# A change to a kernel

A Trainium2 kernel in raw Bass. Each change is traced through the code before it is run; then its result is given, and at the end why.

## The inputs

From the reference program:

~~~python
D_MODEL = 1024
BATCH = 1
SEQ = 256
DEPTH = 1
MOBA_HEADS = 8
MOBA_HEAD_DIM = 64
MOBA_WIDTH = MOBA_HEADS * MOBA_HEAD_DIM
MOBA_BLOCK = 256
MOBA_TOPK = 3
MOBA_QCHUNK = 16
HGRN_HEADS = 4
HGRN_EXPAND = 128
HGRN_HEAD_DIM = 128
HGRN_WIDTH = HGRN_HEADS * HGRN_EXPAND
HGRN_CHUNK = 64
IN_SIZES = (MOBA_WIDTH, MOBA_WIDTH, MOBA_WIDTH,
            HGRN_WIDTH, HGRN_WIDTH, HGRN_WIDTH, HGRN_WIDTH,
            D_MODEL, D_MODEL)
IN_COLS = sum(IN_SIZES)
PEER_HEADS = 8
PEER_NKEYS = 128
PEER_EXPERTS = PEER_NKEYS * PEER_NKEYS
PEER_KEY_DIM = 128
PEER_HALF = PEER_KEY_DIM // 2
PEER_TOPK = 16
PEER_TOKEN_CHUNK = 512
DEEPNORM_ALPHA = (2.0 * DEPTH) ** 0.25
DEEPNORM_BETA = (8.0 * DEPTH) ** -0.25
LN_EPS = 1e-5
RMS_EPS = 1e-6
kernel_name = "hybrid_moba_hgrn2_peer_deepnorm_adaln"
F32 = jnp.float32
_drawn_inputs = setup_inputs
def setup_inputs(seed: int = 0) -> dict:
    key = jax.random.key(seed)
    ks = jax.random.split(key, 20)
    D, L = D_MODEL, DEPTH
    n = jax.random.normal
    return {
        'x': n(ks[0], (BATCH, SEQ, D), F32),
        'c': n(ks[1], (BATCH, D), F32),
        'w_ada': n(ks[2], (L, D, 6 * D), F32) * (0.5 * D ** -0.5),
        'b_ada': n(ks[3], (L, 6 * D), F32) * 0.01,
        'w_in': n(ks[4], (L, D, IN_COLS), F32) * D ** -0.5,
        'w_branch_a': n(ks[5], (L, MOBA_WIDTH, D), F32) * (MOBA_WIDTH ** -0.5 * DEEPNORM_BETA),
        'w_branch_b': n(ks[6], (L, HGRN_WIDTH, D), F32) * (HGRN_WIDTH ** -0.5 * DEEPNORM_BETA),
        'w_out': n(ks[7], (L, D, D), F32) * (D ** -0.5 * DEEPNORM_BETA),
        'hgrn_lb': 1.0 + 0.1 * n(ks[8], (L + 1, HGRN_WIDTH), F32),
        'hgrn_norm_g': 1.0 + 0.01 * n(ks[9], (L, HGRN_WIDTH), F32),
        'ln1_g': 1.0 + 0.01 * n(ks[10], (L, D), F32),
        'ln1_b': 0.01 * n(ks[11], (L, D), F32),
        'peer_wq': n(ks[12], (L, D, PEER_HEADS * PEER_KEY_DIM), F32) * D ** -0.5,
        'peer_subkeys': n(ks[13], (L, PEER_HEADS, 2, PEER_NKEYS, PEER_HALF), F32) * PEER_HALF ** -0.5,
        'peer_u': n(ks[14], (L, PEER_EXPERTS, D), F32) * D ** -0.5,
        'peer_v': n(ks[15], (L, PEER_EXPERTS, D), F32) * DEEPNORM_BETA,
        'ln2_g': 1.0 + 0.01 * n(ks[16], (L, D), F32),
        'ln2_b': 0.01 * n(ks[17], (L, D), F32),
    }
def setup_inputs(seed=0):
    import zlib
    import numpy as np
    out = dict(_drawn_inputs(seed))
    spreads = {}
    factors = {'b_ada': 5.304,
     'hgrn_lb': 23.841,
     'hgrn_norm_g': 200.0,
     'ln1_g': 66.909,
     'ln1_b': 66.349,
     'ln2_g': 194.414,
     'ln2_b': 188.271,
     'w_branch_a': 2.78}
    for name, (base, spread) in spreads.items():
        noise = np.random.default_rng([zlib.crc32(name.encode()), seed]).standard_normal(out[name].shape)
        drawn = base * np.exp(spread * noise) if base else spread * noise
        out[name] = __import__('jax').numpy.asarray(drawn.astype(out[name].dtype))
    for name, factor in factors.items():
        out[name] = (out[name] * factor).astype(out[name].dtype)
    return out
~~~

## The kernel

This version passes the check below. Parts that the changes do not touch are left out, as marked.

~~~python
from contextlib import ExitStack
import concourse.bass as bass
from concourse import mybir
P = 128
F32 = mybir.dt.float32
F32R = mybir.dt.float32r
U32 = mybir.dt.uint32
I32 = mybir.dt.int32
ALU = mybir.AluOpType
ACT = mybir.ActivationFunctionType
AX = mybir.AxisListType.X
T = 256
TT = T // P
# ... lines 14 to 17 left out
HG = 4
CH = 64
NCH = T // CH
NK = 128
PH = 8
TOPK = 16
# ... lines 24 to 26 left out
NEG = -3.0e38
# ... lines 28 to 31 left out
DVE_EVAC = set(range(HQ, HQ + 2)) | set(range(HGATE, HGATE + 2)) | set(range(BRANCH, WQ))
NG = NK // 2
RING = 4
FIRST = 6
# ... lines 36 to 48 stand in the diff
GT2_ROW, GT2_LOAD, GT2_SUM, GT2_ADD = 60, 70, 72, 112
def ada_tile(t):
    half, k = (t % 2, t // 2) if t < 2 * KC else (2, t - 2 * KC)
# ... lines 52 to 56 left out
    return sum(1 for x in range(b + 1) if (x in DVE_EVAC) == mine)
def ada_at(b):
    first = 0
# ... lines 60 to 67 left out
def layer(nc, xT_d, x_d, c_d, ada1_d, w_ada_d, b_cols_d, b_ada_d, w1_d, ws_d, lb_d, norm_g_d, ln1_g_d, ln1_b_d, ln1_cols_d,
          keys_d, u_d, v_d, ln2_g_d, ln2_b_d, x1_d, gates_d, out_d):
    with ExitStack() as ctx:
        base = nc.sbuf_base + (-nc.sbuf_base) % 64
        def sb(name, at, shape, dt=F32):
            return nc.alloc_sbuf_tensor_at(name, [P] + list(shape), dt, offset=base + 4 * at)
        def sem(name):
            return ctx.enter_context(nc.semaphore(name))
# ... lines 76 to 80 left out
        SM, AR = 16384, 17344
        small_at = [SM]
        def small(name, n, dt=F32):
            at = small_at[0]
            small_at[0] += -(-n // 8) * 8
            assert small_at[0] <= AR
            return sb(name, at, [n], dt)
        ident = small("ident", P)
        iota = small("iota", P)
        c_col = small("c_col", KC)
        c_sig = small("c_sig", KC)
# ... lines 92 to 98 stand in the diff
        lb_col = small("lb_col", HG)
        om_lb = small("om_lb", HG)
        mod1 = small("mod1", 2 * KC)
        b_cols = small("b_cols", 2 * KC)
        mod2 = small("mod2", 2 * KC)
        decay = small("decay", HG * NCH)
        rmax = small("rmax", 2 * TT)
# ... lines 106 to 119 left out
        gsum = small("gsum", TT * PH)
        ginv = small("ginv", TT * PH)
# ... lines 122 to 165 left out
        qpT = sb("qpT", AR + 20480, [PH, T])
        keys = sb("keys", AR + 27648, [PH, 2 * NK])
        R0 = AR + 32768
        s_cut = sb("s_cut", R0 + 256, [2, NK])
        cand = sb("cand", R0 + 512, [TOPK, TOPK])
        c_cut = sb("c_cut", R0 + 768, [TOPK * TOPK])
        eq = sb("eq", R0 + 1024, [2, TOPK, TOPK])
        top_v = sb("top_v", R0 + 1536, [2, TOPK])
# ... lines 174 to 190 stand in the diff
        ln2_g = sb("ln2_g", E0 + 3072, [D])
        ln2_b = sb("ln2_b", E0 + 4096, [D])
        z2 = sb("z2", E0 + 5120, [TT, D])
# ... lines 194 to 199 left out
        pw = [bank("pw0"), bank("pw1")]
        pv = [bank("pv0"), bank("pv1")]
        px = [bank("px0"), bank("px1"), bank("px2"), bank("px3")]
# ... lines 203 to 207 left out
        top_f = pv[0][:, P + TOPK:P + 3 * TOPK].rearrange("p (a k) -> p a k", a=2)
# ... lines 209 to 253 left out
        h2_hi_ready, h2_lo_ready = sem("h2_hi_ready"), sem("h2_lo_ready")
        x1_spilled = sem("x1_spilled")
        out_done = sem("out_done")
# ... lines 257 to 265 stand in the diff
        var2_ready, std2_ready, shift_ready, zn_ready, z2_scaled = (sem(s) for s in (
            "var2_ready", "std2_ready", "shift_ready", "zn_ready", "z2_scaled"))
        z2_ready, out0_done = sem("z2_ready"), sem("out0_done")
        block = ctx.enter_context(nc.Block())
        def piece_src(m):
            if m < UP:
                return ws_d[m // 2][:, (m % 2) * 1024:(m % 2 + 1) * 1024]
            src, r = (u_d, m - UP) if m < VP else (v_d, m - VP)
            return src[r // 2][:, (r % 2) * 1024:(r % 2 + 1) * 1024]
        @block.sync
        def _(sp):
            def load_piece(m):
                if m >= RING:
                    sp.wait_ge(lo_ready, m - RING + 1)
                sp.dma_start(raw[:, m % RING], piece_src(m)).then_inc(raw_landed[m % RING], 16)
# ... lines 281 to 283 left out
            def load_ada1(c):
                s = c % CHUNK_SLOTS
                if c >= CHUNK_SLOTS:
                    sp.wait_ge(part_ready, c - CHUNK_SLOTS + 1)
                if 0 < c < KC - 1:
                    sp.dma_start(ada1[s][:, :, :], ada1_d[c]).then_inc(ada1_landed[s], 16)
                else:
                    sp.dma_start(ada1[s][:, 0:4], ada1_d[c][:, 0:4]).then_inc(ada1_landed[s], 16)
                    sp.dma_start(ada1[s][:, 4:8], ada1_d[c][:, 4:8]).then_inc(ada1_end_landed if c else ada1_head_landed, 16)
            def load_raw1(c):
                s = c % CHUNK_SLOTS
                if c >= CHUNK_SLOTS:
                    sp.wait_ge(lo1_ready, c - CHUNK_SLOTS + 1)
                sp.dma_start(raw1[s][:, :], w1_d[c]).then_inc(raw1_landed[s], 16)
            def load_x(c):
                sp.dma_start(xT[:, c], xT_d[c * P:(c + 1) * P]).then_inc(x_chunk_landed[c], 16)
            def load_ada(t):
                third, k, half = ada_tile(t)
                if t >= ADA_SLOTS:
                    sp.wait_ge(ada_done, t - ADA_SLOTS + 1)
# ... lines 304 to 306 left out
            sp.dma_start(c_col[:, :], c_d).then_inc(c_landed, 16)
            load_ada1(0)
            sp.dma_start(raw1[0][:, 0:FW // 2], w1_d[0][:, 0:FW // 2]).then_inc(raw1_landed[0], 16)
            load_x(0)
            sp.dma_start(raw1[0][:, FW // 2:FW], w1_d[0][:, FW // 2:FW]).then_inc(raw1_head_landed, 16)
# ... lines 312 to 319 left out
            sp.dma_start(norm_g[:, :], norm_g_d.partition_broadcast(P)).then_inc(norm_landed, 16)
            for b in range(FIRST + 2, NA):
# ... lines 322 to 324 left out
                if b == BRANCH + 2:
                    sp.wait_ge(pv_done, HEADS)
                    sp.dma_start(x_nat[:, :, :], x_d.rearrange("(a p) n -> p a n", p=P)).then_inc(x_landed, 16)
                    sp.dma_start(ln_cols[:, :], ln1_cols_d).then_inc(x_landed, 16)
                    sp.wait_ge(o_done, TT)
                    sp.dma_start(gt1[:, :], b_ada_d[0:1, 2 * D:3 * D].rearrange("a n -> (a n)").partition_broadcast(P)) \
                        .then_inc(gt1_bias_landed, 16)
                if b == WQ:
                    sp.wait_ge(keys_cleared, 1)
                    for half in range(2):
                        q = slice(half * DH, (half + 1) * DH)
                        sp.dma_start(keys[q, :, half * NK:(half + 1) * NK], keys_d[q]).then_inc(keys_landed, 16)
# ... lines 337 to 348 stand in the diff
                r = m - VP
                if r >= RING:
                    load_gates(r)
                if GT2_LOAD <= r < GT2_LOAD + 4 * KC and (r - GT2_LOAD) % 4 == 0:
                    k = (r - GT2_LOAD) // 4
                    if k == 0:
                        sp.wait_ge(piece_used, VP + GT2_ROW)
                    if k >= 2:
                        sp.wait_ge(gt2_summed, k - 1)
                    sp.dma_start(ada2[k % 2][:, :], w_ada_d[k * P:(k + 1) * P, 3 * D:4 * D]).then_inc(ada2_landed[k % 2], 16)
            for half in range(2):
                q = slice(half * 512, (half + 1) * 512)
                sp.wait_ge(z2_ready, half + 1)
                sp.dma_start(out_d[P:2 * P, q], z2[:, 1, q]).then_inc(out_done, 16)
            sp.wait_ge(out_done, 32)
        @block.gpsimd
        def _(pool):
            n = [0]
            def link(ins):
                n[0] += 1
                ins.then_inc(pool_chain, 1)
                pool.wait_ge(pool_chain, n[0])
            def split_lo(m):
                pool.wait_ge(hi_ready, m + 1)
                nc.gpsimd.tensor_tensor(w_lo[:, m % RING], raw[:, m % RING], w_hi[:, m % RING].bitcast(F32), ALU.subtract) \
                    .then_inc(lo_ready, 1)
            nc.gpsimd.memset(zero[:, :], 0.0).then_inc(zero_ready, 1)
            nc.gpsimd.memset(ones_pp[:, :], 1.0)
            nc.gpsimd.memset(ones_col[:, :], 1.0).then_inc(consts, 1)
            link(nc.gpsimd.memset(ident[:, :], 0.0))
            nc.gpsimd.affine_select(out=ident[:, :], in_=ident[:, :], compare_op=ALU.not_equal, fill=1.0,
                                    base=0, pattern=[[-1, P]], channel_multiplier=1).then_inc(consts, 1)
            link(nc.gpsimd.iota(dist[:, 0:P].bitcast(I32), pattern=[[-1, P]], base=0, channel_multiplier=1))
            link(nc.gpsimd.iota(dist[:, P:3 * P].bitcast(I32), pattern=[[-1, 2 * P]], base=P, channel_multiplier=1))
            link(nc.gpsimd.tensor_copy(dist[:, :], dist[:, :].bitcast(I32)))
            link(nc.gpsimd.affine_select(out=dist[:, 0:P], in_=dist[:, 0:P], compare_op=ALU.is_ge, fill=FAR,
# ... lines 385 to 391 stand in the diff
            link(nc.gpsimd.memset(scan_m[:, :], 1.0))
            nc.gpsimd.memset(scan_m[:, :].rearrange("p (n c) -> p n c", c=CH)[:, :, 0:1], 0.0).then_inc(consts, 1)
            nc.gpsimd.memset(aT[:, :, :, :], 0.0).then_inc(consts, 1)
            table = gates_d.rearrange("(n i f) o -> n i (f o)", i=P, n=ZERO_DMAS)
            def clear(first, last):
# ... lines 397 to 435 stand in the diff
            pool.dma_start(ln1_g[:, :], ln1_g_d.partition_broadcast(P)).then_inc(x1_back, 16)
            pool.dma_start(ln1_b[:, :], ln1_b_d.partition_broadcast(P)).then_inc(x1_back, 16)
            pool.dma_start(gt2_b[:, :], b_ada_d[0:1, 5 * D:6 * D].rearrange("a n -> (a n)").partition_broadcast(P)) \
# ... lines 439 to 442 left out
            for half in range(2):
# ... lines 444 to 447 left out
                nc.gpsimd.tensor_tensor(z2[:, 0, q], z2[:, 0, q], ln2_b[:, q], ALU.add).then_inc(z2_scaled, 1)
# ... lines 449 to 452 left out
        def _(act):
            def copy(out, in_, **kw):
                return nc.scalar.activation(out, in_, ACT.Copy, **kw)
            def split_hi(m):
# ... lines 457 to 459 left out
                copy(w_hi[:, m % RING], raw[:, m % RING]).then_inc(hi_ready, 1)
            def take_query(r):
                act.wait_ge(piece_used, used(WQ + r))
                copy(qpT[:, 2 * r:2 * r + 2], pw[r % 2][:, :].rearrange("p (c t) -> p c t", c=2)).then_inc(act_took, 1)
# ... lines 464 to 468 left out
            nc.scalar.activation(lb_e[:, :], lb_e[:, :], ACT.Exp).then_inc(lb_e_ready, 1)
            def split_hi1(c):
                act.wait_ge(raw1_landed[c % CHUNK_SLOTS], 16 * (c // CHUNK_SLOTS + 1))
                if c == 0:
                    q = slice(0, FW // 2)
                    copy(hi1[0][:, q], raw1[0][:, q]).then_inc(hi1_ready, 1)
                    act.wait_ge(raw1_head_landed, 16)
                    q = slice(FW // 2, FW)
                    copy(hi1[0][:, q], raw1[0][:, q]).then_inc(hi1_ready, 1)
# ... lines 478 to 480 left out
                copy(hi1[c % 2][:, :], raw1[c % CHUNK_SLOTS][:, :]).then_inc(hi1_ready, 1)
# ... lines 482 to 510 left out
            for e in range(FIRST):
                src = acc_bank(e)
                act.wait_ge(first_done, e + 1)
                r = e % 2
                if e < HQ:
                    nc.scalar.activation(lf[:, r * 512:(r + 1) * 512], src[:, :], ACT.Sigmoid).then_inc(act_took, 1)
                elif e < HI:
                    nc.scalar.activation(qh[:, r * 512:(r + 1) * 512], src[:, :], ACT.Sigmoid).then_inc(sig_done, 1)
                else:
                    copy(vh[:, :, r * 256:(r + 1) * 256], src[:, :].rearrange("p (a n) -> p a n", a=TT)).then_inc(act_took, 1)
            for b in range(FIRST + 2, NA):
# ... lines 522 to 526 left out
                if VA <= e < VA + 2:
                    r = e - VA
                    copy(va[:, :, r * 256:(r + 1) * 256], pw[s][:, :].rearrange("p (a n) -> p a n", a=TT)).then_inc(act_took, 1)
# ... lines 530 to 564 left out
                if b == 15:
                    for t, src in enumerate((pv[1], px[3])):
                        act.wait_ge(kl_done, t + 1)
                        copy(kl_nat[:, t], src[:, :].rearrange("p (h t) -> p h t", h=HG)).then_inc(kl_ready, 1)
                if b == 19:
                    for t, src in enumerate((px[3], pv[0])):
                        act.wait_ge(o_done, t + 1)
                        copy(o_nat[:, t], src[:, :]).then_inc(o_copied, 1)
# ... lines 573 to 582 left out
                if 0 <= h < HEADS:
# ... lines 584 to 586 left out
                    copy(pT[:, :], px[1][:, 0:3 * P]).then_inc(pT_ready, 1)
# ... lines 588 to 590 left out
                for h in range(1, HEADS, 2):
                    if b == h + 15:
                        act.wait_ge(pv_done, h + 1)
                        copy(yaT[:, h // 2], px[2][:, 0:T]).then_inc(ya_copied, 1)
# ... lines 595 to 599 left out
                if b == 22:
                    act.wait_ge(ya_copied, HEADS // 2)
                    copy(y_hi[:, 0:4], yaT[:, :, :]).then_inc(act_hi, 1)
# ... lines 603 to 607 left out
                if BRANCH <= e < BRANCH + 4:
                    r = e - BRANCH
                    act.wait_ge(mix_ready, r + 1)
                    copy(m_hi[:, 2 * r:2 * r + 2], mix[:, :].rearrange("p (c t) -> p c t", c=2)).then_inc(m_hi_ready, 1)
# ... lines 612 to 614 left out
                if e == WOUT + 3:
# ... lines 616 to 623 left out
                    def h2_hi(t, half):
                        q = slice(half * 4, half * 4 + 4)
                        copy(a_hi[:, q, t * P:(t + 1) * P], h2f[:, q, t * P:(t + 1) * P]).then_inc(h2_hi_ready, 1)
# ... lines 627 to 653 left out
            split_hi(UP)
            split_hi(UP + 1)
            split_hi(UP + 2)
            take_query(3)
            split_hi(UP + 3)
            def split_w(v):
                act.wait_ge(w_gated, v + 1)
# ... lines 661 to 682 stand in the diff
            nc.scalar.activation(warm[:, :], ones_col[:, :], ACT.Sqrt)
            for t in range(TT):
                act.wait_ge(var2_ready, t + 1)
# ... lines 686 to 692 left out
        def _(pe):
# ... lines 694 to 772 left out
            def after(b):
# ... lines 774 to 831 left out
                def values(h):
# ... lines 833 to 838 left out
                    nc.tensor.matmul(px[2][o, P:T], va[:, 1, v], pT[:, T:3 * P], start=False, stop=True).then_inc(pv_done, 1)
# ... lines 840 to 865 left out
            for b in range(FIRST, NA):
                for h in range(2):
# ... lines 868 to 883 left out
                    elif b < WOUT:
# ... lines 885 to 888 left out
                        columns_piece(m, (pw, pv)[h][b % 2], act_chunk=HG * h, chunks=HG, cols=2 * P,
                                      x_hi=y_hi, x_lo=y_lo)
                    else:
                        if b == WQ and h == 0:
                            transposed_x1()
# ... lines 894 to 906 stand in the diff
                m = UP + 2 * g + e
                pe.wait_ge(lo_ready, m + 1)
# ... lines 909 to 925 stand in the diff
                q = slice(t * P, (t + 1) * P)
                for x, (l, r) in enumerate(((ws_hi, hi), (ws_hi, lo), (ws_lo, hi))):
                    for half in halves:
                        last = nc.tensor.matmul(px[2 * t + half][:, :], l[:, v % RING, q], r[:, half * 512:(half + 1) * 512],
                                                start=v == 0 and x == 0, stop=v == NK - 1 and x == 2)
                return last
# ... lines 932 to 937 stand in the diff
                    last = v_part(v, t)
                last.then_inc(piece_used, 1)
                if v == GT2_ADD:
                    pe.wait_ge(gt2_summed, KC)
                    for half in range(2):
                        for s in range(2):
                            last = nc.tensor.matmul(pw[half][:, :], ones_pp[:, :], gt2_acc[s][:, half * 512:(half + 1) * 512],
# ... lines 945 to 954 left out
        def _(dve):
            v = nc.vector
            chain = {"n": 0, "at": None}
            def link(ins):
                chain["n"] += 1
                ins.then_inc(dve_chain, 1)
                dve.wait_ge(dve_chain, chain["n"] if chain["at"] is None else chain["at"] + chain["n"])
            def mark(ins, s, value):
                ins.then_inc(s, 1)
                dve.wait_ge(s, value)
            def split_lo(m):
                dve.wait_ge(hi_ready, m + 1)
                v.tensor_tensor(w_lo[:, m % RING], raw[:, m % RING], w_hi[:, m % RING].bitcast(F32), ALU.subtract).then_inc(lo_ready, 1)
            def sum_ada(t):
# ... lines 969 to 974 left out
                if k == 0:
                    ins = v.tensor_scalar(a, ada[:, t % ADA_SLOTS], sc_col[:, k:k + 1], None, ALU.mult)
                else:
                    ins = v.scalar_tensor_tensor(a, ada[:, t % ADA_SLOTS], sc_col[:, k:k + 1], a, ALU.mult, ALU.add)
                ins.then_inc(ada_done, 1)
            def split_lo1(c):
                if c == 0:
                    for h in range(2):
                        q = slice(h * FW // 2, (h + 1) * FW // 2)
                        dve.wait_ge(hi1_ready, h + 1)
                        ins = v.tensor_tensor(lo1[0][:, q], raw1[0][:, q], hi1[0][:, q].bitcast(F32), ALU.subtract)
                    ins.then_inc(lo1_ready, 1)
# ... lines 987 to 992 left out
            def sum_part(c, ks):
# ... lines 994 to 996 left out
                for k in ks:
# ... lines 998 to 1002 left out
                    if k < 2:
                        ins = v.tensor_scalar(a, ada1[s][:, k], sc_col[:, k:k + 1], None, ALU.mult)
                    else:
# ... lines 1006 to 1009 left out
                        ins = v.scalar_tensor_tensor(a, ada1[s][:, k], sc_col[:, k:k + 1], a, ALU.mult, ALU.add)
                    if k < KC - 2:
                        ins.then_inc(sum_chain, 1)
                    if k == KC - 1:
                        ins.then_inc(part_ready, 1)
            def h_lo(c):
                dve.wait_ge(h_hi_ready, c + 1)
                v.tensor_tensor(a_lo[:, c], xT[:, c], a_hi[:, c].bitcast(F32), ALU.subtract).then_inc(h_lo_ready, 1)
# ... lines 1018 to 1044 left out
            for b in range(FIRST, NA):
# ... lines 1046 to 1082 left out
                if b == 8:
# ... lines 1084 to 1087 left out
                    full = [P, HG * NCH, CH]
# ... lines 1089 to 1099 left out
                for n in range(NCH - 1):
                    if b == (16, 17, 17)[n]:
                        dve.wait_ge(ds_done, n + 1)
                        src = (pv[0], pv[1], px[3])[n]
# ... lines 1104 to 1146 left out
                if BRANCH <= e < BRANCH + 4:
# ... lines 1148 to 1154 left out
                    ins = v.tensor_tensor(br_b[:, :], pv[s][:, :], sig_b[:, q].rearrange("p c t -> p (c t)"), ALU.mult)
# ... lines 1156 to 1169 left out
                if WOUT <= e < WQ - 1:
# ... lines 1171 to 1175 left out
                    ins = v.tensor_tensor(x1[:, :, q], pw[s][:, :].rearrange("p (a n) -> p a n", a=TT),
# ... lines 1177 to 1191 left out
                if e == WQ - 1:
                    q = slice(3 * 256, 4 * 256)
                    def tile(t):
                        dve.wait_ge(tile0_done if t == 0 else piece_used, 1 if t == 0 else used(e))
                        ins = v.tensor_tensor(x1[:, t, q], (pw, pv)[t][s][:, 0:256], gt1[:, q], ALU.mult)
# ... lines 1197 to 1203 left out
                        v.tensor_scalar(std[:, t:t + 1], mv[:, 2 * t + 1:2 * t + 2], LN_EPS, None, ALU.add).then_inc(var_ready, 1)
# ... lines 1205 to 1207 left out
                    def h2_lo(t, half):
                        k = slice(half * 4, half * 4 + 4)
                        dve.wait_ge(h2_hi_ready, 2 * t + half + 1)
                        v.tensor_tensor(a_lo[:, k, t * P:(t + 1) * P], h2f[:, k, t * P:(t + 1) * P],
                                        a_hi[:, k, t * P:(t + 1) * P].bitcast(F32), ALU.subtract).then_inc(h2_lo_ready, 1)
# ... lines 1213 to 1224 left out
                    for k in range(4):
                        ins = v.tensor_scalar(h2f[:, k, P:T], px[2][:, k * P:(k + 1) * P],
                                              mod2[:, KC + k:KC + k + 1], mod2[:, k:k + 1], ALU.mult, ALU.add)
                    ins.then_inc(h2f_ready, 1)
# ... lines 1229 to 1234 left out
            iota16 = pv[0][:, 0:TOPK]
            def go(ins):
                chain["n"] += 1
                ins.then_inc(dve_chain, 1)
                return chain["n"]
            def need(c):
                dve.wait_ge(dve_chain, c)
            def scored(i):
                return [px[i // 2 % 4][:, (i % 2) * T + a * P:(i % 2) * T + (a + 1) * P] for a in range(2)]
            def upper_half(i):
                s = scored(i)
                if i % 2 == 0:
                    dve.wait_ge(score_done, i // 2 + 1)
                at["first"] = [go(v.max(top_v[:, a, 0:8], s[a])) for a in range(2)]
                need(at["first"][0])
                v.max_index(top_i[:, 0, 0:8], top_v[:, 0, 0:8], s[0])
                at["cut"] = go(v.match_replace(s_cut[:, 0], top_v[:, 0, 0:8], s[0], NEG))
            def lower_half(i):
                s = scored(i)
                need(at["first"][1])
                v.max_index(top_i[:, 1, 0:8], top_v[:, 1, 0:8], s[1])
                v.match_replace(s_cut[:, 1], top_v[:, 1, 0:8], s[1], NEG).then_inc(score_used, 1)
                need(at["cut"])
                second = go(v.max(top_v[:, 0, 8:16], s_cut[:, 0]))
                need(second)
                v.max_index(top_i[:, 0, 8:16], top_v[:, 0, 8:16], s_cut[:, 0])
            def candidates(i):
                dve.wait_ge(score_used, i + 1)
                second = go(v.max(top_v[:, 1, 8:16], s_cut[:, 1]))
                need(second)
                moved = go(v.tensor_copy(top_b, top_v[:, 1]))
                found = go(v.max_index(top_i[:, 1, 8:16], top_v[:, 1, 8:16], s_cut[:, 1]))
                need(moved)
                at["made"] = go(v.tensor_tensor(cand[:, :, :], top_v[:, 0].unsqueeze(2).broadcast_to([P, TOPK, TOPK]),
                                                top_b.unsqueeze(1).broadcast_to([P, TOPK, TOPK]), ALU.add))
                need(found)
                at["named"] = go(v.tensor_copy(top_f, top_i[:, :, :]))
# ... lines 1272 to 1286 stand in the diff
                need(halves)
# ... lines 1288 to 1364 stand in the diff
                if r + 1 < NK:
                    gate_w(r + 1)
                split_lo(VP + r)
                split_w(r)
                if GT2_SUM <= r < GT2_SUM + 4 * KC and (r - GT2_SUM) % 4 == 0:
# ... lines 1370 to 1372 left out
                    if k < 2:
                        ins = v.tensor_scalar(a[:, :], ada2[k % 2][:, :], sc_col[:, k:k + 1], None, ALU.mult)
                    else:
                        dve.wait_ge(gt2_summed, k - 1)
                        ins = v.scalar_tensor_tensor(a[:, :], ada2[k % 2][:, :], sc_col[:, k:k + 1], a[:, :], ALU.mult, ALU.add)
                    ins.then_inc(gt2_summed, 1)
                if r == GT2_ADD + 4:
                    dve.wait_ge(gt2_done, 1)
                    dve.wait_ge(gt2_bias_landed, 16)
                    for half in range(2):
                        q = slice(half * 512, (half + 1) * 512)
                        ins = v.tensor_tensor(gt2_b[:, q], pw[half][:, :], gt2_b[:, q], ALU.add)
                    ins.then_inc(gt2_added, 1)
# ... lines 1386 to 1402 left out
            def deviation(t):
                link(v.bn_aggr(mv[:, 2 * t:2 * t + 2], bn[:, 12 * t:12 * t + 12]))
                v.tensor_scalar(std[:, t:t + 1], mv[:, 2 * t + 1:2 * t + 2], LN_EPS, None, ALU.add).then_inc(var2_ready, 1)
# ... lines 1406 to 1414 left out
            for half in range(2):
                y, q = px[2 + half], slice(half * 512, (half + 1) * 512)
                link(v.scalar_tensor_tensor(y[:, :], y[:, :], mv[:, 2:3], ln2_g[:, q], ALU.subtract, ALU.mult))
                v.scalar_tensor_tensor(z2[:, 1, q], y[:, :], rstd[:, 1:2], ln2_b[:, q], ALU.mult, ALU.add).then_inc(z2_ready, 1)
def kernel(**inputs):
# ... lines 1420 to 1426 left out
    def rows(w):
# ... lines 1428 to 1440 left out
    arrays = {
# ... lines 1442 to 1445 left out
        "ln1_cols": np.concatenate([y.reshape(KC, P).T for y in (a["ln1_b"][0], a["ln1_g"][0], a["b_ada"][0, 3 * D:4 * D],
                                                                 a["b_ada"][0, 4 * D:5 * D])], axis=1),
        "keys": a["peer_subkeys"][0].transpose(1, 3, 0, 2).reshape(P, PH, NK),
        "u": u, "v": v, "ln2_g": a["ln2_g"][0], "ln2_b": a["ln2_b"][0],
    }
    arrays = {"in_" + k: np.ascontiguousarray(x) for k, x in arrays.items()}
# ... lines 1452 to 1458 stand in the diff
    return r.results[0]["out_0"].reshape(1, T, D)
~~~

## The check

Each version is built for the chip and then run in the instruction-level simulator with its race detector on. The run must end, and the outputs must be finite and agree with the reference within bounds. A version can fail by a data race, a semaphore race, a deadlock, NaN or inf, wrong values, a read of memory that it has not written, or a refusal by the build. The simulator fills memory that was never written with NaN and refuses most reads of bytes that still belong to an earlier tile.

## Change 1, to the kernel above

~~~diff
--- before.py
+++ after.py
@@ -36,13 +36,18 @@
 FW = 256 * FIRST
 UP = 2 * (NA - FIRST)
 VP = UP + NK
-UNITS = TT * PH
-SCORES_AFTER = (7, 12, 17, 22)
-POOL_PIECES = 16
-PER_UNIT = 6
-EXP_AFTER = (6, 20, 32, 44)
+SCORES_AFTER = (4, 8, 11, 14)
+POOL_PIECES = 26
+EXP_AFTER = (12, 36)
+NORMAL_AT = 74
+INDEX_AFTER = 38
+OH = P // 4
+OH_AT = [82 + 11 * n // 8 for n in range(OH)]
+GA_U = OH_AT[0] // 2
 ZERO = 256
-ZERO_DMAS = 32
+ZERO_DMAS = 16
+def taken(g):
+    return sum(1 for p in OH_AT if p // 2 <= g)
 ADA_W, ADA_SLOTS = 1024, 4
 ADA_TILES = 3 * KC
 CHUNK_SLOTS = 3
@@ -92,7 +97,7 @@
         sc_col = small("sc_col", KC)
         ones_col = small("ones_col", 1)
         ones_pp = small("ones_pp", P)
-        token = small("token", TT)
+        token = small("token", 1)
         lb_raw = small("lb_raw", 2 * HG)
         lb_max = small("lb_max", HG)
         lb_e = small("lb_e", 2 * HG)
@@ -174,17 +179,20 @@
         top_i = sb("top_i", R0 + 1568, [2, TOPK], U32)
         pos = sb("pos", R0 + 1632, [TOPK], U32)
         posf = sb("posf", R0 + 1680, [2, TOPK])
-        best = sb("best", R0 + 1712, [UNITS, TOPK])
-        gate = sb("gate", R0 + 1968, [UNITS, TOPK])
-        ij = sb("ij", R0 + 2224, [2, UNITS, TOPK])
-        place = sb("place", R0 + 2736, [UNITS, TOPK], I32)
-        place_f = sb("place_f", R0, [4, TOPK])
+        best = [sb("best0", R0 + 1712, [PH, TOPK]), sb("best1", R0 + 2816, [PH, TOPK])]
+        ij = [sb("ij0", R0 + 1840, [2, PH, TOPK]), sb("ij1", R0 + 2560, [2, PH, TOPK])]
+        gate = [sb("gate0", AR + 126 * T, [PH, TOPK]), sb("gate1", R0 + 2432, [PH, TOPK])]
+        place = sb("place", AR + 127 * T, [PH, TOPK], I32)
+        place_f = sb("place_f", R0 + 2096, [PH, TOPK])
         zero = sb("zero", AR + 35328, [ZERO])
         W = sb("W", AR, [NK, T])
+        oh_i = [sb(f"oh_i{k}", AR + 32768 + 1024 * k, [4, P]) for k in range(2)]
+        oh_j = [sb(f"oh_j{k}", AR + 32768 + 1024 * k + 512, [4, P]) for k in range(2)]
         ws_hi = sb("ws_hi", AR + 32768, [RING, T], F32R)
         ws_lo = sb("ws_lo", AR + 33792, [RING, T], F32R)
-        g_row = sb("g_row", AR + 34816, [RING, T])
-        assert base + 4 * (AR + 34816 + RING * T) <= nc.sbuf_usable_end
+        idx = sb("idx", AR + 34816, [3, P])
+        g_row = sb("g_row", AR + 34816, [RING, P])
+        assert base + 4 * (R0 + 2944) <= nc.sbuf_usable_end
         E0, E_ROWS = AR, 36
         x1_b = sb("x1_b", E0, [TT, D])
         gt2_b = sb("gt2_b", E0 + 2048, [D])
@@ -257,9 +265,12 @@
         score_done, score_used = sem("score_done"), sem("score_used")
         best_ready, gate_exp, gate_ready = sem("best_ready"), sem("gate_exp"), sem("gate_ready")
         zero_ready, zero_landed = sem("zero_ready"), sem("zero_landed")
-        scattered = [sem(f"scattered{t}") for t in range(TT)]
+        idxT_done, idx_ready = sem("idxT_done"), sem("idx_ready")
+        scattered = sem("scattered")
         g_landed = [sem(f"g_landed{s}") for s in range(RING)]
-        u_out, w_gated = sem("u_out"), sem("w_gated")
+        u_out, u_gated, w_gated = sem("u_out"), sem("u_gated"), sem("w_gated")
+        oh_ready, oh_used, g_lower_taken, g_upper_taken = (sem(s) for s in (
+            "oh_ready", "oh_used", "g_lower_taken", "g_upper_taken"))
         wsplit_hi, wsplit_lo = sem("wsplit_hi"), sem("wsplit_lo")
         end_landed, y_done = sem("end_landed"), sem("y_done")
         x1_back = sem("x1_back")
@@ -337,12 +348,12 @@
             def load_gates(r):
                 if r >= RING:
                     sp.wait_ge(w_gated, r - RING + 1)
-                sp.dma_start(g_row[:, r % RING], gates_d[r * P * T:(r + 1) * P * T].rearrange("(i t) o -> i (t o)", i=P)) \
+                sp.dma_start(g_row[:, r % RING], gates_d[r * P * P:(r + 1) * P * P].rearrange("(i t) o -> i (t o)", i=P)) \
                     .then_inc(g_landed[r % RING], 16)
             for m in range(UP, VP + NK):
                 if m == VP:
-                    for t in range(TT):
-                        sp.wait_ge(scattered[t], 16 * PH * TOPK)
+                    sp.wait_ge(scattered, 16 * PH * TOPK)
+                    sp.wait_ge(oh_ready, OH)
                     for r in range(RING):
                         load_gates(r)
                 load_piece(m)
@@ -385,7 +396,7 @@
                                          base=0, pattern=[[-1, P]], channel_multiplier=1))
             nc.gpsimd.affine_select(out=dist[:, P:3 * P], in_=dist[:, P:3 * P], compare_op=ALU.is_ge, fill=FAR,
                                     base=P, pattern=[[-1, 2 * P]], channel_multiplier=1).then_inc(consts, 1)
-            link(nc.gpsimd.iota(token[:, :].bitcast(I32), pattern=[[P, TT]], base=0, channel_multiplier=1))
+            link(nc.gpsimd.iota(token[:, :].bitcast(I32), pattern=[[0, 1]], base=0, channel_multiplier=1))
             nc.gpsimd.tensor_copy(token[:, :], token[:, :].bitcast(I32))
             link(nc.gpsimd.iota(iota[:, :].bitcast(I32), pattern=[[1, P]], base=0, channel_multiplier=0))
             nc.gpsimd.tensor_copy(iota[:, :], iota[:, :].bitcast(I32)).then_inc(consts, 1)
@@ -397,39 +408,35 @@
                 for n in range(first, last):
                     pool.wait_ge(lo_ready, 4 + 46 * n // ZERO_DMAS)
                     pool.dma_start(table[n].rearrange("i (a f) -> i a f", f=ZERO),
-                                   zero[:, :].unsqueeze(1).broadcast_to([P, NK * T // ZERO // ZERO_DMAS, ZERO])) \
+                                   zero[:, :].unsqueeze(1).broadcast_to([P, NK * P // ZERO // ZERO_DMAS, ZERO])) \
                         .then_inc(zero_landed, 16)
             pool.wait_ge(zero_ready, 1)
-            clear(0, 9)
+            clear(0, 5)
             pool.wait_ge(aT_copied, TT)
             nc.gpsimd.affine_select(out=aT[:, :, :, :].rearrange("p a h t -> p (a h) t"),
                                     in_=aT[:, :, :, :].rearrange("p a h t -> p (a h) t"),
                                     compare_op=ALU.is_ge, fill=0.0, base=0,
                                     pattern=[[0, TT * HG], [1, P]], channel_multiplier=-1).then_inc(aT_ready, 1)
-            clear(9, 25)
+            clear(5, 12)
             pool.wait_ge(mod2_done, 1)
             pool.wait_ge(gt1_done, 1)
             nc.gpsimd.memset(keys[:, :, :], 0.0).then_inc(keys_cleared, 1)
-            clear(25, 28)
+            clear(12, 14)
             for t in range(TT):
                 pool.wait_ge(xn_ready[t], 2)
             pool.dma_start(x1_d.rearrange("(a p) n -> p a n", p=P), x1[:, :, :]).then_inc(x1_spilled, 16)
-            clear(28, ZERO_DMAS)
+            clear(14, ZERO_DMAS)
             pool.wait_ge(lo_ready, UP)
             for m in range(UP, UP + POOL_PIECES):
                 split_lo(m)
             pool.wait_ge(zero_landed, 16 * ZERO_DMAS)
-            for c in range(PH // 2):
-                pool.wait_ge(gate_ready, c + 1)
-                for h in range(2):
-                    for t in range(TT):
-                        if 2 * c + h:
-                            pool.wait_ge(scattered[t], 16 * TOPK * (2 * c + h))
-                        i = 4 * c + 2 * t + h
-                        for k in range(TOPK):
-                            nc.gpsimd.indirect_dma_start(gates_d, bass.IndirectOffsetOnAxis(ap=place[:, i, k:k + 1], axis=0),
-                                                         gate[:, i, k:k + 1], None, compute_op=ALU.add) \
-                                .then_inc(scattered[t], 16)
+            pool.wait_ge(gate_ready, 1)
+            for h in range(PH):
+                if h:
+                    pool.wait_ge(scattered, 16 * TOPK * h)
+                for k in range(TOPK):
+                    nc.gpsimd.indirect_dma_start(gates_d, bass.IndirectOffsetOnAxis(ap=place[:, h, k:k + 1], axis=0),
+                                                 gate[0][:, h, k:k + 1], None, compute_op=ALU.add).then_inc(scattered, 16)
             pool.wait_ge(piece_used, VP + E_ROWS)
             pool.wait_ge(x1_spilled, 16)
             pool.dma_start(x1_b[:, :, :], x1_d.rearrange("(a p) n -> p a n", p=P)).then_inc(x1_back, 16)
@@ -661,22 +668,38 @@
                 if v >= RING:
                     act.wait_ge(piece_used, VP + v - RING + 1)
                 copy(ws_hi[:, v % RING], W[:, v]).then_inc(wsplit_hi, 1)
+            def take_upper(n):
+                act.wait_ge(oh_used, n + 1)
+                row, t = OH_AT[n] // 2 * 2, T - 4 * n - 4
+                copy(W[:, row:NK, t:t + 4], px[n % 4][:, :].rearrange("p (t j) -> p j t", t=4)[:, row:NK]) \
+                    .then_inc(g_upper_taken, 1)
             for g in range(NG):
                 if g == 8:
                     act.wait_ge(x1_spilled, 16)
                 if g == NG - 1:
+                    act.wait_ge(scattered, 16 * PH * TOPK)
                     for r in range(RING):
                         split_w(r)
                 split_hi(UP + 2 * g + 4)
+                if g == INDEX_AFTER + 1:
+                    act.wait_ge(idxT_done, 1)
+                    copy(idx[:, :, :], pv[1][:, 0:3 * P].rearrange("p (a t) -> p a t", a=3)).then_inc(idx_ready, 1)
+                if 2 * g in OH_AT:
+                    take_upper(OH_AT.index(2 * g))
                 act.wait_ge(piece_used, UP + 2 * g + 2)
-                nc.scalar.activation(W[:, 2 * g:2 * g + 2], pw[g % 2][:, :].rearrange("p (j t) -> p j t", j=2), ACT.Gelu) \
-                    .then_inc(u_out, 1)
+                src = pw[g % 2][:, :].rearrange("p (j t) -> p j t", j=2)
+                left = T - 4 * taken(g)
+                last = nc.scalar.activation(W[:, 2 * g:2 * g + 2, 0:left], src[:, :, 0:left], ACT.Gelu)
+                if left < T:
+                    last = nc.scalar.activation(src[:, :, left:T], src[:, :, left:T], ACT.Gelu)
+                last.then_inc(u_out, 1)
                 split_hi(UP + 2 * g + 5)
-                for c in range(PH // 2):
-                    if g == EXP_AFTER[c]:
-                        q = slice(4 * c, 4 * c + 4)
-                        act.wait_ge(best_ready, c + 1)
-                        nc.scalar.activation(gate[:, q], gate[:, q], ACT.Exp).then_inc(gate_exp, 1)
+                if 2 * g + 1 in OH_AT:
+                    take_upper(OH_AT.index(2 * g + 1))
+                for t in range(TT):
+                    if g == EXP_AFTER[t]:
+                        act.wait_ge(best_ready, t + 1)
+                        nc.scalar.activation(gate[t][:, :], gate[t][:, :], ACT.Exp).then_inc(gate_exp, 1)
             for v in range(NK - RING):
                 split_hi(VP + v + RING)
                 split_w(v + RING)
@@ -894,13 +917,13 @@
                         columns_piece(m, pw[b % 2][:, h * T:(h + 1) * T], halves=2 if b == WQ and h == 0 else None)
                 after(b)
             def scores(n):
-                c, t = divmod(n, TT)
-                if n < 4:
+                t, c = divmod(n, PH // 2)
+                if t == 0:
                     pe.wait_ge(act_took, evac_count(WQ + c))
                 else:
-                    pe.wait_ge(score_used, 2 * (n - 4) + 2)
+                    pe.wait_ge(score_used, 2 * c + 2)
                 for h in range(2):
-                    last = nc.tensor.matmul(px[n % 4][:, h * T:(h + 1) * T], qpT[:, 2 * c + h, t * P:(t + 1) * P],
+                    last = nc.tensor.matmul(px[c][:, h * T:(h + 1) * T], qpT[:, 2 * c + h, t * P:(t + 1) * P],
                                             keys[:, 2 * c + h], start=True, stop=True)
                 last.then_inc(score_done, 1)
             def u_piece(g, e):
@@ -909,17 +932,37 @@
                 if e == 0:
                     if g < 2:
                         pe.wait_ge(act_took, evac_count(WQ + 2 + g))
+                    elif g - 2 < GA_U:
+                        pe.wait_ge(u_out, g - 1)
                     else:
-                        pe.wait_ge(u_out, g - 1)
+                        pe.wait_ge(u_gated, g - 1 - GA_U)
                 columns_piece(m, pw[g % 2][:, e * T:(e + 1) * T])
+            def transposed():
+                pe.wait_ge(gate_ready, 2)
+                for a, src in enumerate((ij[1][:, 0], ij[1][:, 1], gate[1][:, :, :])):
+                    last = nc.tensor.transpose(pv[1][:, a * P:(a + 1) * P], src.rearrange("p h k -> p (h k)"), ident[:, :])
+                last.then_inc(idxT_done, 1)
+            def one_hots(n):
+                pe.wait_ge(oh_ready, n + 1)
+                if n >= 4:
+                    pe.wait_ge(g_lower_taken, n - 3)
+                    pe.wait_ge(g_upper_taken, n - 3)
+                for y in range(4):
+                    last = nc.tensor.matmul(px[n % 4][:, y * P:(y + 1) * P], oh_i[n % 2][:, y], oh_j[n % 2][:, y],
+                                            start=True, stop=True)
+                last.then_inc(oh_used, 1)
             pe.wait_ge(keys_landed, 32)
             for n in range(4):
                 scores(n)
             for g in range(NG):
                 for e in range(2):
                     u_piece(g, e)
+                    if 2 * g + e in OH_AT:
+                        one_hots(OH_AT.index(2 * g + e))
                 if g in SCORES_AFTER:
                     scores(4 + SCORES_AFTER.index(g))
+                if g == INDEX_AFTER:
+                    transposed()
             def v_part(v, t, halves=(0, 1)):
                 m = VP + v
                 hi, lo = weights(m)
@@ -932,6 +975,8 @@
             def v_ready(v):
                 pe.wait_ge(lo_ready, VP + v + 1)
                 pe.wait_ge(wsplit_lo, v + 1)
+            pe.wait_ge(g_lower_taken, OH)
+            pe.wait_ge(g_upper_taken, OH)
             for v in range(NK - RING):
                 v_ready(v)
                 for t in range(TT):
@@ -1272,15 +1317,15 @@
             def best_eight(i):
                 flat = cand[:, :, :].rearrange("p a b -> p (a b)")
                 need(at["made"])
-                first = go(v.max(best[:, i, 0:8], flat))
+                first = go(v.max(best[i // PH][:, i % PH, 0:8], flat))
                 need(first)
-                v.max_index(pos[:, 0:8], best[:, i, 0:8], flat)
-                at["cut"] = go(v.match_replace(c_cut[:, :], best[:, i, 0:8], flat, NEG))
+                v.max_index(pos[:, 0:8], best[i // PH][:, i % PH, 0:8], flat)
+                at["cut"] = go(v.match_replace(c_cut[:, :], best[i // PH][:, i % PH, 0:8], flat, NEG))
             def next_eight(i):
                 need(at["cut"])
-                second = go(v.max(best[:, i, 8:16], c_cut[:, :]))
+                second = go(v.max(best[i // PH][:, i % PH, 8:16], c_cut[:, :]))
                 need(second)
-                found = go(v.max_index(pos[:, 8:16], best[:, i, 8:16], c_cut[:, :]))
+                found = go(v.max_index(pos[:, 8:16], best[i // PH][:, i % PH, 8:16], c_cut[:, :]))
                 need(found)
                 v.tensor_single_scalar(pos2[:, 0], pos[:, :], 4, op=ALU.logical_shift_right)
                 halves = go(v.tensor_single_scalar(pos2[:, 1], pos[:, :], TOPK - 1, op=ALU.bitwise_and))
@@ -1288,77 +1333,102 @@
                 at["places"] = go(v.tensor_copy(posf[:, :, :], pos2))
             def names(i):
                 need(at["places"])
-                hit = [go(v.tensor_tensor(eq[:, a], posf[:, a].unsqueeze(2).broadcast_to([P, TOPK, TOPK]),
-                                          iota16.unsqueeze(1).broadcast_to([P, TOPK, TOPK]), ALU.is_equal)) for a in range(2)]
+                full = [P, 2, TOPK, TOPK]
+                hit = go(v.tensor_tensor(eq[:, :, :, :], posf[:, :, :].unsqueeze(3).broadcast_to(full),
+                                         iota16.unsqueeze(1).unsqueeze(1).broadcast_to(full), ALU.is_equal))
                 need(at["named"])
-                key = []
-                for a in range(2):
-                    need(hit[a])
-                    key.append(go(v.tensor_tensor(eq[:, a], eq[:, a], top_f[:, a].unsqueeze(1).broadcast_to([P, TOPK, TOPK]),
-                                                  ALU.mult)))
-                for a in range(2):
-                    need(key[a])
-                    at["last"] = go(v.tensor_reduce(ij[:, a, i], eq[:, a], AX, ALU.add))
+                need(hit)
+                key = go(v.tensor_tensor(eq[:, :, :, :], eq[:, :, :, :], top_f.unsqueeze(2).broadcast_to(full), ALU.mult))
+                need(key)
+                at["last"] = go(v.tensor_reduce(ij[i // PH][:, :, i % PH], eq[:, :, :, :], AX, ALU.add))
             at = {}
             steps = (upper_half, lower_half, candidates, best_eight, next_eight, names)
-            def gates(c):
-                q = slice(4 * c, 4 * c + 4)
+            def gates(t):
                 need(at["last"])
-                v.tensor_tensor(gate[:, q], best[:, q], best[:, q, 0:1].broadcast_to([P, 4, TOPK]), ALU.subtract) \
+                v.tensor_tensor(gate[t][:, :, :], best[t][:, :, :], best[t][:, :, 0:1].broadcast_to([P, PH, TOPK]), ALU.subtract) \
                     .then_inc(best_ready, 1)
-                for t in range(TT):
-                    ins = v.tensor_scalar(place_f[:, 2 * t:2 * t + 2], ij[:, 0, 4 * c + 2 * t:4 * c + 2 * t + 2], float(T),
-                                          token[:, t:t + 1], ALU.mult, ALU.add)
-                need(go(ins))
-                v.scalar_tensor_tensor(place[:, q], ij[:, 1, q], float(P * T), place_f[:, :, :], ALU.mult, ALU.add)
-            def normal(c):
-                q = slice(4 * c, 4 * c + 4)
-                dve.wait_ge(gate_exp, c + 1)
-                need(go(v.tensor_reduce(gsum[:, q], gate[:, q], AX, ALU.add)))
+                if t == 0:
+                    need(go(v.tensor_scalar(place_f[:, :, :], ij[0][:, 0], float(P), token[:, 0:1], ALU.mult, ALU.add)))
+                    v.scalar_tensor_tensor(place[:, :, :], ij[0][:, 1], float(P * P), place_f[:, :, :], ALU.mult, ALU.add)
+            def normal(t):
+                q = slice(t * PH, (t + 1) * PH)
+                dve.wait_ge(gate_exp, t + 1)
+                need(go(v.tensor_reduce(gsum[:, q], gate[t][:, :, :], AX, ALU.add)))
                 need(go(v.reciprocal(ginv[:, q], gsum[:, q])))
-                v.tensor_tensor(gate[:, q], gate[:, q], ginv[:, q].unsqueeze(2).broadcast_to([P, 4, TOPK]),
+                v.tensor_tensor(gate[t][:, :, :], gate[t][:, :, :], ginv[:, q].unsqueeze(2).broadcast_to([P, PH, TOPK]),
                                 ALU.mult).then_inc(gate_ready, 1)
+            def one_hots(n):
+                k, t = n % 2, P - 4 * n - 4
+                if n == 0:
+                    dve.wait_ge(idx_ready, 1)
+                if n >= 2:
+                    dve.wait_ge(oh_used, n - 1)
+                v.tensor_tensor(oh_j[k][:, :, :], iota[:, :].unsqueeze(1).broadcast_to([P, 4, P]),
+                                idx[:, 1, t:t + 4].unsqueeze(2).broadcast_to([P, 4, P]), ALU.is_equal)
+                for y in range(4):
+                    last = v.tensor_scalar(oh_i[k][:, y], iota[:, :], idx[:, 0, t + y:t + y + 1], idx[:, 2, t + y:t + y + 1],
+                                           ALU.is_equal, ALU.mult)
+                last.then_inc(oh_ready, 1)
+            def take_lower(n):
+                rows, t = OH_AT[n] // 2 * 2, T - 4 * n - 4
+                dve.wait_ge(g_upper_taken, n + 1)
+                dve.wait_ge(u_out, OH_AT[n] // 2)
+                w = W[:, 0:rows, t:t + 4]
+                v.tensor_tensor(w, px[n % 4][:, :].rearrange("p (t j) -> p j t", t=4)[:, 0:rows], w, ALU.mult) \
+                    .then_inc(g_lower_taken, 1)
+            def gate_u(g):
+                dve.wait_ge(u_out, g + 1)
+                dve.wait_ge(g_upper_taken, taken(g))
+                w = W[:, 2 * g:2 * g + 2, T - 4 * taken(g):T]
+                v.tensor_tensor(w, pw[g % 2][:, :].rearrange("p (j t) -> p j t", j=2)[:, :, T - 4 * taken(g):T], w, ALU.mult) \
+                    .then_inc(u_gated, 1)
             dve.wait_ge(zero_landed, 16 * ZERO_DMAS)
-            for i in range(4):
+            for i in range(PH):
                 for step in steps:
                     step(i)
             gates(0)
-            upper_half(4)
-            lower_half(4)
-            normal(0)
+            upper_half(PH)
+            lower_half(PH)
             dve.wait_ge(lo_ready, UP + POOL_PIECES)
             m = UP + POOL_PIECES
-            for i in range(4, UNITS):
+            for i in range(PH, TT * PH):
                 for n, step in enumerate(steps):
                     split_lo(m)
                     m += 1
-                    if i > 4 or n > 1:
+                    if i > PH or n > 1:
                         step(i)
-                    if i > 4 and i % 4 == 0 and n == 4:
-                        normal(i // 4 - 1)
-                if i % 4 == 3:
-                    gates(i // 4)
-            while m < VP:
-                split_lo(m)
-                m += 1
-                if m == UP + POOL_PIECES + PER_UNIT * (UNITS - 4) + 5:
-                    normal(PH // 2 - 1)
+                    if i == PH and n == 1:
+                        normal(0)
+            gates(1)
             def gate_w(r):
                 dve.wait_ge(g_landed[r % RING], 16 * (r // RING + 1))
                 dve.wait_ge(u_out, r // 2 + 1)
-                v.tensor_tensor(W[:, r], W[:, r], g_row[:, r % RING], ALU.mult).then_inc(w_gated, 1)
+                v.tensor_tensor(W[:, r, 0:P], W[:, r, 0:P], g_row[:, r % RING], ALU.mult).then_inc(w_gated, 1)
             def split_w(r):
                 dve.wait_ge(wsplit_hi, r + 1)
                 if r >= RING:
                     dve.wait_ge(piece_used, VP + r - RING + 1)
                 v.tensor_tensor(ws_lo[:, r % RING], W[:, r], ws_hi[:, r % RING].bitcast(F32), ALU.subtract).then_inc(wsplit_lo, 1)
-            for r in range(RING):
-                gate_w(r)
-            for r in range(2):
-                split_lo(VP + r)
-            for r in range(RING):
-                split_w(r)
-            split_lo(VP + 2)
+            for p in range(m - UP - 3, 2 * NG):
+                split_lo(UP + p + 3)
+                if p == NORMAL_AT:
+                    normal(1)
+                if p == OH_AT[0] - 3:
+                    one_hots(0)
+                    one_hots(1)
+                if p in OH_AT:
+                    n = OH_AT.index(p)
+                    take_lower(n)
+                    if n + 2 < OH:
+                        one_hots(n + 2)
+                if p == 2 * NG - 2:
+                    for r in range(RING):
+                        gate_w(r)
+                if p == 2 * NG - 1:
+                    for r in range(RING):
+                        split_w(r)
+                if p % 2 and p // 2 >= GA_U:
+                    gate_u(p // 2)
             split_lo(VP + 3)
             gate_w(RING)
             for r in range(RING, NK):
@@ -1452,7 +1522,7 @@
     nc = bacc.Bacc("TRN2", target_bir_lowering=False, num_devices=1)
     args = [nc.dram_tensor(k, x.shape, mybir.dt.from_np(x.dtype), kind="ExternalInput").ap() for k, x in arrays.items()]
     args.append(nc.dram_tensor("x1_spill", (T, D), F32).ap())
-    args.append(nc.dram_tensor("gates_spill", (NK * P * T, 1), F32).ap())
+    args.append(nc.dram_tensor("gates_spill", (NK * P * P, 1), F32).ap())
     args.append(nc.dram_tensor("out_0", (T, D), F32, kind="ExternalOutput").ap())
     layer(nc, *args)
     r = run_bass_kernel_spmd(nc, [arrays], core_ids=[0])
~~~

### Trace

1. Hunks in order.
 - Constants: `OH_AT`, `taken`, `GA_U`, 16 zero DMAs, 26 Pool pieces.
 - `token` shrinks to one column.
 - Buffers: `best`, `ij` and `gate` split by tile. `gate[0]` and `place` sit in W rows 126 and 127. New `oh_i`, `oh_j`, `idx`; `g_row` halves.
 - Semaphores: one `scattered`; new `idxT_done`, `idx_ready`, `u_gated`, `oh_ready`, `oh_used`, and the two taken counts.
 - SP: gate rows of P*P, and a wait on `oh_ready`.
 - Pool: clears regrouped, scatter for tile 0 only.
 - ACT: `take_upper`, the idx copy, split Gelu, two Exps.
 - PE: scores tile-major, `transposed`, `one_hots`, px waits.
 - DVE: merged `names`, per-tile gates, one-hots, `take_lower`, `gate_u`, a new tail loop.
 - Host: smaller `gates_spill`.

2. Space from R0 = AR+32768, in floats.
 - best0 1712–1840, ij0 1840–2096, place_f 2096–2224, idx 2048–2432, gate1 2432–2560, ij1 2560–2816 (over `zero`), best1 2816–2944.
 - oh pair 0 is 0–1024, pair 1 is 1024–2048, the same bytes as ws_hi and ws_lo. g_row is 2048–2560.
 - The old end was R0+3072 and the new end is R0+2944, so space shrinks.

3. Does ij1 overwrite `zero` while the clears read it? DVE starts the selection only after `dve.wait_ge(zero_landed, 16 * ZERO_DMAS)`, that is 256, all 16 DMAs. Each clear covers f = 2097152/16/128 = 1024 = 4·256 floats, so the shapes match.

4. Table index: `place` = j·16384 + i·128 + token. `load_gates(r)` reads 16384 elements with i on partitions and t along the row, giving W[i, r, 0:128]. That agrees. Each indirect DMA has 128 distinct tokens, and the 16 choices of one head are distinct experts. Heads are separated by the wait on 256·h, the total of everything issued before, so no accumulate overlaps another on one element.

5. Are `gate[0]` and `place` destroyed early? They occupy columns 0–127 of rows 126 and 127. `take_upper(n)` writes rows up to 127, but at columns 252−4n, never below 128. Gelu at g=63 has left = 256−4·32 = 128 and does touch them; ACT first runs `act.wait_ge(scattered, 16 * PH * TOPK)`. Whether an omitted buffer lives there at the first write is not printed. W also covers qpT (rows 80–87) and keys (108–115); their last reader is scores(7) after g=14, ahead of one_hots(0) on PE's in-order queue.

6. Selection order. Unit i is tile i//8, head i%8; `scored` picks px[i//2 % 4], and scores(n) writes px[c] with c = n%4. scores(4) waits for score_used 2, scores(7) for 8. DVE finishes units 0–7 without needing any of its own piece splits, while Pool covers UP..UP+25. scores(4) comes after g=4, so upper_half(8) can proceed.

7. First Exp: ACT at g=12 splits hi 28 and 29. Those need lo_ready UP+26, which Pool supplies, and best_ready 1. DVE reaches normal(0) after split_lo UP+27, whose hi came at g=11. No cycle. Second: gates(1) follows split UP+73. ACT Exp at g=36 needs pieces through UP+73. normal(1) at p=74 follows split UP+77, whose hi is from g=36.

8. Merged `names`: patterns are [P,2,16,16], three free dimensions, matching the three 3-D patterns the Trainium skill gives tensor_tensor. Each takes one PSUM input (iota16 or top_f) and one SBUF input. `need(hit)`, `need(named)` and `need(key)` guard the read-after-writes. The reduce yields [P,2,16], as `ij[..][:, :, i % PH]` is.

9. Transposes: PE after g=38 waits gate_ready 2, which DVE reaches at p=74 having split UP+77, the last piece of g=38. ACT at g=39 first does split_hi(UP+82), needing piece UP+78 used; DVE provides its lo at p=75 without waiting on idx. Then ACT copies idx, over the dead tail of ij0 and over place_f. DVE reaches one_hots(0) at p=79 after split_lo(UP+82), whose hi precedes the idx copy. This closes without a cycle.

10. One-hot arithmetic: idx is [choice, token]. oh_i[choice, i] = (iota==i)·gate, oh_j[choice, j] = (iota==j). The matmul gives [i, j] summed over 128 choices. Token P−4n−4+y lands at W column T−4n−4+y. Both pointer scalars are fp32.

11. Trips: OH_AT begins 82, 83, 84, 86, 87, 88, 90 and ends at 82+341//8 = 124. At g=41 taken is 2, left 248. take_upper(0) and (1) fill rows 82–127 of columns 252–255 and 248–251. Gelu leaves columns 248–255 in pw, and gate_u(41) multiplies rows 82 and 83 after u_out 42 and g_upper_taken 2. take_lower(0) and (1) multiply rows 0–81 after u_out 41. For n=31, row 124: taken(62)=32, columns 128–131. Every element in the upper half is gated exactly once.

12. PSUM banks. Can ACT and DVE read one px bank together? `take_lower` waits g_upper_taken n+1, so they are serial. PE rewrites px[n%4] only after both counts reach n−3. For n<4, oh_ready puts PE behind DVE's score reads. On pw, piece g=43 waits u_gated 1, which is gate_u(41), itself behind Gelu; g=42 waits u_out 41, and no gate_u exists for g=40. No two engines meet in a bank.

13. Progress of the tail. At p=2g−3 DVE runs gate_u(g−2), having already split UP+2g, and Gelu(g−2) needs only pieces through UP+2g−3. For odd p, take_lower waits for ACT after Gelu(g), with pieces through 2g+1 already split. oh_used needed by one_hots(n+2) is n+1, already met by take_upper(n).

14. Hand-over at VP. SP waits oh_ready 32; one_hots(31) is built at p=OH_AT[29]=121, before ACT needs raw VP at g=62. DVE at p=126 splits VP+1 (hi at the end of g=62), then gates rows 0–3. ACT at g=63 waits for those, fills ws_hi, then splits VP+2; DVE at p=127 uses it, then does split_w and gate_u(63). Both queues advance.

15. Does ws_hi overwrite one-hots still read by PE? ACT executed take_upper(31), waiting oh_used 32, at g=62. DVE's ws_lo write follows take_lower(31), hence g_upper_taken 32. g_row overwrites idx and gate1 only after oh_ready 32, which follows every idx read and, through idx_ready and idxT_done, the transposes.

16. After the loop PE waits both taken counts at 32 before v matmuls reuse px; pw is reused for gt2 only at v=112, after wsplit_lo increments that follow gate_u(63).

17. Weighing: no fault found. The riskiest access is ACT's early write of W's upper columns beside `gate[0]` and `place`; the disjoint columns, and `act.wait_ge(scattered, 16 * PH * TOPK)` before the lower ones, close it. The residual doubt is the omitted arena layout. The forecast is a pass.

Verdict before the run: it passes the check (chance of passing: 82 in 100).

### Result

The version passed the check. It also gave the right result on a Trainium2 chip.

## Why change 1 passed

A near version failed with a data race:

~~~text
RaceCondition: Single-core race (core 0)
WRITE(g_row_166) without proper synchronization with prior op READ(idx_165) which is DVE instruction #999, but this WRITE is only synchronized with DVE instructions through #996. The current op is SDMA packets on HWDGE queue of SP (qSPDynamicHW) engines 0,1,2,3,4,5,6,7,8,9,10,11,12,13,14,15 (#242 on engine 0).
[cut]
~~~

From that version to this one:

~~~diff
--- before.py
+++ after.py
@@ -354,4 +354,5 @@
                 if m == VP:
                     sp.wait_ge(scattered, 16 * PH * TOPK)
+                    sp.wait_ge(oh_ready, OH)
                     for r in range(RING):
                         load_gates(r)
~~~

The weakest place is the reuse of the `idx` bytes by `g_row`: both start at `AR + 34816`, so gate-row slot 0 covers exactly `idx[:, 0]`, slot 1 `idx[:, 1]`, slot 2 `idx[:, 2]`. `sp.wait_ge(oh_ready, OH)` keeps the four `load_gates` behind the last increment of `one_hots(31)`, the final reader of `idx`.

The near version lacks only that line, and its message names a g_row write against a DVE read of idx. `scattered` says nothing about `one_hots`. SP's remaining tie to DVE is the `lo_ready` wait in `load_piece`: before `m == VP` the last one, for VP−1, asks for VP−4, that is the split of UP+123, made at p=120. After that split DVE runs `take_lower(28)` and `one_hots(30)`, whose first instruction reads `idx[:, 1]` and whose second reads `idx[:, 0]` and `idx[:, 2]`. Counting from #996 as that split, #999 is that second instruction, and slot 0 is `idx[:, 0]`. This mapping of ids is likely, since the message prints no names for them.

The rule comes from the code and the message: a DMA into reused bytes that another engine reads must wait on a semaphore that follows their last read. DVE is strict FIFO by the skill page, so the last increment covers the earlier reads.

The trace in hindsight. The forecast was right. Step 15 decided it: "g_row overwrites idx and gate1 only after oh_ready 32" is the line whose removal gives the race, and step 14 shows that the wait does not stall, since `one_hots(31)` is built at p=121 and raw VP is needed at g=62. Step 17 ranks the W columns above this reuse, yet the reuse was closed. Recounted numbers hold: OH_AT[29]=121, OH_AT[31]=124, idx 2048–2432, g_row 2048–2560. The progress arguments of steps 7, 9 and 13 lean on the body of ACT's `split_hi`, partly left out; the passing run settles them. It also settles, for the simulator, step 5's doubt over an unseen buffer in W's rows; the chip run gave the right result.

To carry over. When a DMA target is laid over a small operand buffer that another engine still reads, check that the issuing queue waits on a semaphore that follows the last read, since a wait on an earlier instruction of that engine, such as a piece split, leaves the later reads uncovered.
